# A change to a kernel

A Trainium2 kernel in raw Bass. Each change is traced through the code before it is run; then its result is given, and at the end why.

## The inputs

From the reference program:

~~~python
D_MODEL = 1024
BATCH = 1
SEQ = 1024
DEPTH = 1
DEC_BATCH = 8
DEC_SEQ = 1
PAST_LEN = 1024
PAGE_SIZE = 128
DIL_GROUPS = ((128, 1), (512, 4), (2048, 16))
N_GROUPS = len(DIL_GROUPS)
HEADS_PER_GROUP = 4
ATT_HEADS = N_GROUPS * HEADS_PER_GROUP
ATT_HEAD_DIM = 64
ATT_WIDTH = ATT_HEADS * ATT_HEAD_DIM
ATT_OUT_WIDTH = HEADS_PER_GROUP * ATT_HEAD_DIM
ALIBI_EXP = 8.0
DN_HEADS = 4
DN_HEAD_DIM = 128
DN_WIDTH = DN_HEADS * DN_HEAD_DIM
DN_CONV = 4
DN_CHUNK = 64
DT_MIN = 1e-3
DT_MAX = 1e-1
D_FF = 2816
FFN_CONV = 3
DEEPNORM_ALPHA = (2 * DEPTH) ** 0.25
DEEPNORM_BETA = (8 * DEPTH) ** -0.25
LN_EPS = 1e-5
RMS_EPS = 1e-6
OFF_DN_QKV = 3 * ATT_WIDTH
OFF_DN_Z = OFF_DN_QKV + 3 * DN_WIDTH
OFF_DN_BETA = OFF_DN_Z + DN_WIDTH
OFF_DN_A = OFF_DN_BETA + DN_HEADS
OFF_GATE = OFF_DN_A + DN_HEADS
IN_WIDTH = OFF_GATE + 2 * D_MODEL
kernel_name = 'hybrid_dilated_attn_gated_deltanet_convffn_deepnorm_step'
~~~

The reference program's inputs, by name, type and shape:

~~~text
x_prompt: float32 [1, 1024, 1024]
x_sample: float32 [8, 1, 1024]
cache_kv_w128: float32 [1, 8, 128, 2, 4, 64]
cache_kv_w512: float32 [1, 8, 512, 2, 4, 64]
cache_kv_w2048: float32 [1, 8, 1024, 2, 4, 64]
state_dn_conv: float32 [1, 8, 3, 1536]
state_dn_S: float32 [1, 8, 4, 128, 128]
state_ffn_conv: float32 [1, 8, 2, 2816]
w_in: float32 [1, 1024, 6408]
w_dn_conv: float32 [1, 4, 1536]
dn_a_log: float32 [1, 4]
dn_dt_bias: float32 [1, 4]
dn_onorm_w: float32 [1, 128]
w_att_out: float32 [1, 256, 1024]
w_dn_out: float32 [1, 512, 1024]
w_o: float32 [1, 1024, 1024]
ln1_g: float32 [1, 1024]
ln1_b: float32 [1, 1024]
w_up: float32 [1, 1024, 5632]
w_ffn_conv: float32 [1, 3, 2816]
b_ffn_conv: float32 [1, 2816]
w_down: float32 [1, 2816, 1024]
ln2_g: float32 [1, 1024]
ln2_b: float32 [1, 1024]
~~~

## The kernel

This version passes the check below. Parts that the changes do not touch are left out, as marked.

~~~python
import numpy as np
import concourse.bass as bass
from concourse import mybir
from contextlib import ExitStack
F32 = mybir.dt.float32
F32R = mybir.dt.float32r
ALU = mybir.AluOpType
ACT = mybir.ActivationFunctionType
AX = mybir.AxisListType
P = 128
D_MODEL, SEQ, SAMPLES = 1024, 1024, 8
D_FF = 2816
# ... lines 13 to 15 left out
DN_H, DN_D = 4, 128
TOK = SEQ + SAMPLES
THIRDS = 3
TW = TOK // THIRDS
# ... lines 20 to 51 left out
SPOTS, SPOT = 4, TW // 4
PAIRS = KT // 2
# ... lines 54 to 61 left out
def third(j):
    return slice(j * TW, (j + 1) * TW)
def build(nc, I, O):
    ctx = ExitStack()
    with ctx:
        def sem(name):
            return ctx.enter_context(nc.semaphore(name))
        def held(stack, name, shape, dt=F32):
            return stack.enter_context(nc.sbuf_tensor(name, shape, dt))
# ... lines 71 to 80 left out
        ident = cst[:, C_ID:C_ID + P]
# ... lines 82 to 160 left out
        late = ExitStack()
        with late:
            hh = held(late, "hh", [P, THIRDS, KT, TW], F32R)
            hl = held(late, "hl", [P, THIRDS, KT, TW], F32R)
            acc = held(late, "acc", [P, KT, TOK])
            ab = held(late, "ab", [P, 2 + TOK])
            cc = held(late, "cc", [P, TOK])
            gl = held(late, "gl", [P, TOK])
# ... lines 169 to 175 stand in the diff
            dwh = held(part, "dwh", [P, KT - 1, PIECES[-1] * P], F32R)
            dwl = held(part, "dwl", [P, KT - 1, PIECES[-1] * P], F32R)
            dws = held(part, "dws", [P, KT - 3, PIECES[-1] * P])
        U = ctx.enter_context(nc.psum_tensor("U", [P, 3, 512], F32))
        B34 = ctx.enter_context(nc.psum_tensor("B34", [P, 2, 512], F32))
        B56 = ctx.enter_context(nc.psum_tensor("B56", [P, 2, 512], F32))
# ... lines 182 to 203 left out
        sample_rows = sem("sample_rows")
        samp_in, samp_pe, samp_act, samp_dve = sem("samp_in"), sem("samp_pe"), sem("samp_act"), sem("samp_dve")
        dcst_in, dn_in, z_in, att_in = sem("dcst_in"), sem("dn_in"), sem("z_in"), sem("att_in")
        used = sem("used")
        gates_in = [sem("gates_in0"), sem("gates_in1")]
        merged, m_high, m_low, acc_in = sem("merged"), sem("m_high"), sem("m_low"), sem("acc_in")
        ln_sq, ln_sum, ln_stat, ln_var, ln_root, ln_mean, ln_wide, ln_cent, ln_aff, h_high, h_low, ln_step = (
            sem(n) for n in ("ln_sq", "ln_sum", "ln_stat", "ln_var", "ln_root", "ln_mean", "ln_wide", "ln_cent", "ln_aff",
                             "h_high", "h_low", "ln_step"))
        fstate_in, f_zero, a_taken, f_step, f_gelu, f_prod, f_high, f_low = (
            sem(n) for n in ("fstate_in", "f_zero", "a_taken", "f_step", "f_gelu", "f_prod", "f_high", "f_low"))
        y_stored, ftail_stored = sem("y_stored"), sem("ftail_stored")
        last_in = [sem(f"last_in{n}") for n in range(3)]
        ds_in, ds_pe, ds_act, ds_dve, ds_scaled, ds_prod, ds_new, ds_o = (
            sem(n) for n in ("ds_in", "ds_pe", "ds_act", "ds_dve", "ds_scaled", "ds_prod", "ds_new", "ds_o"))
# ... lines 219 to 256 left out
        class Steps:
            def __init__(self, eng, s):
                self.eng, self.s, self.base, self.n = eng, s, 0, 0
            def item(self, index, per):
                self.base, self.n, self.per = index * per, 0, per
            def link(self, ins):
                self.n += 1
                ins.then_inc(self.s, 1)
                self.eng.wait_ge(self.s, self.base + self.n)
# ... lines 266 to 321 left out
        def tiles():
            u = U_GATE + EARLY
            for i, n in enumerate(BESIDE_TILE):
# ... lines 325 to 340 left out
            return tuple(h[:, f // 2 - 1].rearrange("p k t -> p (k t)")[:, c] for h in (hh, hl))
        def last_slices():
            for j in range(THIRDS):
# ... lines 344 to 349 stand in the diff
            for n in LAST_SUMS.get(s, (s - 1,)):
                SUMMED[n] = s
        def two(q):
            return slice(2 * q, 2 * q + 2)
        def ffn_tiles(eng, f0, n):
            if f0 == 0:
                yield from peeled(0, 2)
                yield from pairs(eng, 2, n - 2)
            else:
# ... lines 359 to 364 stand in the diff
            for n in PIECES:
                yield n, f0, u0, before
                f0, u0, before = f0 + n, u0 + 2 * n + KT, before + 3 * KT
        block = ctx.enter_context(nc.Block())
        @block.sync
        def _(sp):
# ... lines 371 to 453 left out
            def decays(t):
                sp.dma_start(ET[:].rearrange("p h q -> p (h q)"), g_scr[t:t + 1, :].to_broadcast([P, DN_H * P])).then_inc(
# ... lines 456 to 509 left out
            def x_of(f, n):
                sp.dma_start(acc[:, bass.ds(f, n), :], I["xT"][:, bass.ds(f, n), :]).then_inc(acc_in, 16)
# ... lines 512 to 542 left out
            for j in range(THIRDS):
                for q in range(PAIRS):
                    sp.wait_ge(ln_aff, (THIRDS + j) * PAIRS + q + 1)
                    sp.dma_start(O["y"][:, two(q), third(j)], acc[:, two(q), third(j)]).then_inc(y_stored, 16)
            sp.wait_ge(y_stored, 16 * THIRDS * PAIRS)
# ... lines 548 to 550 left out
        def _(pool):
            def low(u, par):
                pool.wait_ge(w_hi, u + 1)
                nc.gpsimd.tensor_tensor(wl[:, par, :], stage[:, par, :], wh[:, par, :].bitcast(F32),
                                        ALU.subtract).then_inc(w_lo, 1)
# ... lines 556 to 586 left out
            def root(ln, j):
                pool.wait_ge(ln_var, ln * THIRDS + j + 1)
                nc.gpsimd.tensor_tensor(lst[0:SPOT, j, 8:12], lst[0:SPOT, j, 4:8], mhalf[0:SPOT, 0:SPOTS], ALU.pow).then_inc(
                    ln_root, 1)
            def h_lows(j, q):
                pool.wait_ge(h_high, j * PAIRS + q + 1)
                nc.gpsimd.tensor_tensor(hl[:, j, two(q), :], acc[:, two(q), third(j)], hh[:, j, two(q), :].bitcast(F32),
                                        ALU.subtract).then_inc(h_low, 1)
# ... lines 595 to 597 left out
            for f in range(2, KT):
                a, b = mix_weights(f)
                pool.wait_ge(w_hi, U_MIX + f + 1)
                nc.gpsimd.tensor_tensor(b, stage[:, f % 2, :], a.bitcast(F32), ALU.subtract).then_inc(w_lo, 1)
            root(0, 0)
            root(0, 1)
# ... lines 604 to 611 left out
            root(0, 2)
# ... lines 613 to 615 left out
            for u, par, _ in pairs(pool, U_FFN + 3, U_LAST - U_FFN - 2):
                low(u, 1 - par)
            for u in range(U_LAST + 1, UNITS):
                n = u - U_LAST - 1
                pool.wait_ge(w_hi, u + 1)
                src = stage[:, u % 2, 0:PIECES[-1] * P] if n < 2 else dws[:, n - 2, :]
                nc.gpsimd.tensor_tensor(dwl[:, n, :], src, dwh[:, n, :].bitcast(F32), ALU.subtract).then_inc(w_lo, 1)
            for j in range(THIRDS):
                root(1, j)
        @block.tensor
        def _(pe):
            def products(dst, par, j, ks, x=None, first=True, last=True):
                hi, lo = x or (xh, xl)
                for n, (k, xk) in enumerate(ks):
                    w = slice(k * P, (k + 1) * P)
                    for m, (a, b) in enumerate(((wh, hi), (wl, hi), (wh, lo))):
                        col = b[:, j, xk, :] if hi is hh else b[:, xk, third(j)]
# ... lines 633 to 644 left out
            ba_bank = (B34[0:16, 0, 0:TW], B34[0:16, 1, 0:TW], B56[0:16, 0, 0:TW])
            pe.wait_ge(wba_split, 2)
            for k in range(KT):
# ... lines 648 to 650 left out
                for j in range(THIRDS):
                    nc.tensor.matmul(ba_bank[j], wbr[:, k, :], xh[:, k, third(j)], start=first, stop=False)
                for j in range(THIRDS):
                    nc.tensor.matmul(U[:, j, 0:TW], wh[:, 0, w], xh[:, k, third(j)], start=first, stop=False)
                pe.wait_ge(w_lo, 1)
                for j in range(THIRDS):
                    nc.tensor.matmul(U[:, j, 0:TW], wl[:, 0, w], xh[:, k, third(j)], start=False, stop=False)
                pe.wait_ge(x_lo, k + 1)
                for j in range(THIRDS):
                    ins = nc.tensor.matmul(ba_bank[j], wbr[:, k, :], xl[:, k, third(j)], start=False, stop=last)
                if last:
                    ins.then_inc(ba_rows, 1)
                for j in range(THIRDS):
                    ins = nc.tensor.matmul(U[:, j, 0:TW], wh[:, 0, w], xl[:, k, third(j)], start=False, stop=last)
# ... lines 665 to 680 left out
            for b, par, g, n, prev, kind in blocks_of(pe):
# ... lines 682 to 697 left out
                for j in range(2):
                    ins = nc.tensor.transpose(B7[:, j * P:(j + 1) * P], v_st[:, j, :], ident)
# ... lines 700 to 704 left out
                for slot in range(HPG):
                    for part in range(parts):
                        c = ((slot % 2) * 2 + part) * P
                        ins = nc.tensor.transpose(B56[:, slot // 2, c:c + P], pb[:, slot, part, :], ident)
# ... lines 709 to 721 left out
            def quarter(u, par, j, c):
                if c == 0:
                    pe.wait_ge(taken, u * 3 + (j - 2))
                for m in range(4 * c, 4 * c + 4):
                    a, x = ((wh, xh), (wl, xh), (wh, xl))[m % 3]
                    k = m // 3
                    ins = nc.tensor.matmul(U[:, j, 0:TW], a[:, par, k * P:(k + 1) * P], x[:, k, third(j)],
# ... lines 729 to 825 left out
            for i, u, units in tiles():
# ... lines 827 to 867 left out
                for lv in range(LEVELS):
# ... lines 869 to 878 left out
                    elif lv == LEVELS - 2:
                        for h, n, r, c in quarter_blocks((0, 2)):
                            ins = nc.tensor.matmul(B56[QUARTER[n + 1], 1, c], Lo32[r, h, :], X[r, h, :], start=True,
                                                   stop=True)
                    else:
                        pe.wait_ge(xt_diag, i * 2 + 1)
                        for h in range(DN_H):
                            ins = nc.tensor.matmul(B56[HI, 1, h * HB:(h + 1) * HB], Loff[LO, h, :], Xw[LO, h, :],
# ... lines 887 to 892 left out
                    if lv == 5:
# ... lines 894 to 896 left out
                        for n in range(2):
                            ins = nc.tensor.transpose(B34[:, 0, n * P:(n + 1) * P], ao[:].rearrange(
                                "p h e -> p (h e)")[:, n * P:(n + 1) * P], ident)
# ... lines 900 to 906 left out
                    if lv < LEVELS - 2:
                        for h, n, r, c in quarter_blocks():
                            ins = nc.tensor.matmul(B56[r, 0, c], XTq[r, h, :], Y[r, h, :], start=True, stop=True)
# ... lines 910 to 912 left out
                    elif lv == LEVELS - 2:
                        for h, n, r, c in quarter_blocks((1,)):
                            ins = nc.tensor.matmul(B56[r, 0, c], XTq[r, h, :], Y[r, h, :], start=True, stop=True)
# ... lines 916 to 936 left out
            nc.tensor.matmul(B34[:, 1, 64:128], s64[0:64, 1, 0:1].to_broadcast([64, P]), ident[0:64, 0:64], start=True,
# ... lines 938 to 948 left out
            for n in range(8):
                h, b0 = n // 2, n % 2 * 4
                pe.wait_ge(ds_scaled, n + 1)
                bank = B56[:, n % 2, :]
                nc.tensor.matmul(bank, dcst[:, D_ONE:D_ONE + P], sdv[:, n % 2].rearrange("p i k -> p (i k)"),
                                 start=True, stop=False)
                for i in range(4):
                    col = h * SAMPLES + b0 + i
                    ins = nc.tensor.matmul(bank[:, i * P:(i + 1) * P], s64[:, 4, col:col + 1].to_broadcast([P, P]),
# ... lines 958 to 968 left out
            nc.tensor.matmul(B34[:, 1, 64:96], s64[0:32, 1, 1:2].to_broadcast([32, P]), ident[0:32, 0:32], start=True,
                             stop=True).then_inc(ds_pe, 1)
            beside.rest()
            dbank = (B34[:, 0, :], B34[:, 1, :], B56[:, 0, :])
# ... lines 973 to 981 left out
                    products(dbank[j][:, 0:TW], par, j, [(k, k) for k in range(2, 6)], (oh, ol)).then_inc(slice_done, 1)
            for f in range(2):
                branch(f, f, f == 0)
# ... lines 985 to 991 stand in the diff
                    for w in range(SPOTS):
                        a, c = j * TW + w * SPOT, 8 * j + n * SPOTS + w
# ... lines 994 to 1009 stand in the diff
                pe.wait_ge(w_lo, u + 1)
                products(U[:, j, 0:TW], par, j, ks, parts).then_inc(slice_done, 1)
            def last_later(u, n, before, last, count, read=None):
# ... lines 1013 to 1022 left out
            def mix_products(f, j, s, ks, first=True, last=True):
                a, b = mix_weights(f)
                for k in ks:
                    c = slice(k * P, (k + 1) * P)
                    for m, (w, x) in enumerate(((a, xh), (b, xh), (a, xl))):
                        ins = nc.tensor.matmul(U[:, s % 3, 0:TW], w[:, c], x[:, k, third(j)],
                                               start=first and k == ks[0] and m == 0, stop=last and k == ks[-1] and m == 2)
                return ins
            for f, j, s in mix_slices():
# ... lines 1032 to 1042 left out
                beside = {16: (ln_stats, 0), 17: (ln_stats, 1), 18: (ln_spread, 0), 19: (ln_spread, 1)}.get(s)
# ... lines 1044 to 1054 left out
            def first_tile():
                pe.wait_ge(w_lo, U_FFN + 1)
                for j in range(THIRDS):
# ... lines 1058 to 1061 left out
                    for q in range(PAIRS):
                        pe.wait_ge(h_low, j * PAIRS + q + 1)
                        ffn_slice(OPEN_A[j], 0, j, slice(2 * q, 2 * q + 2), q == 0, q == PAIRS - 1)
# ... lines 1065 to 1121 left out
        def _(act):
# ... lines 1123 to 1125 left out
            act.dma_start(bac[:], I["bac"].to_broadcast([P, 2, DN_H])).then_inc(consts_in, 16)
            def high(u, par):
                act.wait_ge(w_in[par], (u - par) * 8 + 16)
                after(act, slice_done, u * 3 - 3)
                nc.scalar.activation(wh[:, par, :], stage[:, par, :], ACT.Copy).then_inc(w_hi, 1)
            def take(u, j, dst):
                act.wait_ge(slice_done, u * 3 + (j + 1))
                nc.scalar.activation(dst, U[:, j, 0:TW], ACT.Copy).then_inc(taken, 1)
            act.wait_ge(wba_in, 16)
            nc.scalar.activation(wbr[:, :, 0:8], wba[:], ACT.Copy).then_inc(wba_split, 1)
            high(0, 0)
            for k in range(KT):
                act.wait_ge(x_in[k // 2], 16)
                nc.scalar.activation(xh[:, k, :], xraw[:, k, :], ACT.Copy).then_inc(x_hi, 1)
# ... lines 1140 to 1147 left out
            nc.scalar.activation(babuf[:, 2], babuf[:, 0], ACT.Tanh, scale=0.5).then_inc(ba_act, 1)
            nc.scalar.activation(babuf[:, 4], babuf[:, 3], ACT.Exp, scale=-1.0).then_inc(ba_act, 1)
# ... lines 1150 to 1153 left out
            for b, par, g, n, prev, kind in blocks_of(act):
# ... lines 1155 to 1167 left out
                nc.scalar.activation(vtok[:, par, :], B7[:, 0:256], ACT.Copy).then_inc(v_taken, 1)
# ... lines 1169 to 1184 left out
                nc.scalar.activation(dst, src, ACT.Copy).then_inc(pt_taken, 1)
# ... lines 1186 to 1189 left out
                if kind == "dn":
                    act.wait_ge(conv_step, f * CONV_STEPS + CONV_STEPS)
                    nc.scalar.activation(thb[:, 0:SEQ], cb[:, 0:SEQ], ACT.Tanh, scale=0.5).then_inc(conv_tanh, 1)
                elif kind == "z":
                    act.wait_ge(taken, u * 3 + 3)
                    nc.scalar.activation(thb[:], pre[:, par, 3:3 + TOK], ACT.Tanh, scale=0.5).then_inc(conv_tanh, 1)
                    if isinstance(b, int) and b == 2 * BLOCKS + 4:
                        act.wait_ge(conv_step, 12 * CONV_STEPS + SAMPLE_STEPS)
                        nc.scalar.activation(sacc[:, 1], sacc[:, 0], ACT.Tanh, scale=0.5).then_inc(sample_rows, 1)
            def start_unit(u, par):
                high(u + 1, 1 - par)
            def quarter(u, par, j, c):
                if c == 5:
# ... lines 1203 to 1205 left out
                    nc.scalar.activation(gth[:, par, third(j)], U[:, j, 0:TW], ACT.Tanh, scale=0.5).then_inc(taken, 1)
# ... lines 1207 to 1213 left out
            nc.scalar.activation(flat[:, 2048:2304], B7[0:SAMPLES, 0:256], ACT.Copy).then_inc(samp_act, 1)
            act.wait_ge(samp_act, 1)
            nc.scalar.activation(sq[:, :, 0, :], sq[:, :, 0, :], ACT.Copy, scale=HD ** -0.5).then_inc(samp_act, 1)
# ... lines 1217 to 1219 left out
            nc.scalar.activation(qb[:, 2, :], B34[:, 1, 0:256], ACT.Copy).then_inc(samp_act, 1)
# ... lines 1221 to 1230 left out
            nc.scalar.activation(oh[:, 0:2, SEQ:TOK], osp, ACT.Copy).then_inc(ao_high, 1)
# ... lines 1232 to 1237 left out
            nc.scalar.activation(onh[:], cst[:, C_ON:C_ON + 1], ACT.Copy, scale=0.5).then_inc(cf_act, 1)
            nc.scalar.activation(gT[:], B56[0:DN_H * TILES, 0, 0:P], ACT.Copy).then_inc(g_turned, 1)
# ... lines 1240 to 1246 left out
            def decayed_out(t):
                act.wait_ge(ks_done, t + 1)
                after(act, of_low, t)
                for h in range(DN_H):
                    ins = nc.scalar.activation(of[:, h, :], B34[:, 1, h * P:(h + 1) * P], ACT.Identity, bias=0.0,
                                               scale=cf[:, 1, t * DN_H + h:t * DN_H + h + 1])
                ins.then_inc(qs_taken, 1)
            def update_of(t):
                act.wait_ge(u_done, t + 1)
                nc.scalar.activation(us[:], B34[:, 0, :], ACT.Copy, scale=-1.0).then_inc(u_taken, 1)
# ... lines 1257 to 1259 left out
            def out_high(t):
                act.wait_ge(of_ready, t + 1)
                nc.scalar.activation(oh[:, 2:6, t * P:(t + 1) * P], of[:], ACT.Copy).then_inc(of_high, 1)
# ... lines 1263 to 1265 left out
            for i, u, units in tiles():
                beside = Beside(u, u % 2, units, quarter, start_unit)
                f_turn, f_keys, f_mask, f_x, f_level, f_scan = FILLS[units]
                if i < TILES:
                    act.wait_ge(front_done, i * 4 + 1)
                    nc.scalar.activation(sqk[:].rearrange("p h k -> p (h k)"), B7[:, :], ACT.Square, scale=0.5).then_inc(
# ... lines 1272 to 1285 left out
                nc.scalar.activation(sqq[:].rearrange("p h k -> p (h k)"), B56[:, 0, :], ACT.Square, scale=0.5).then_inc(
# ... lines 1287 to 1292 left out
                nc.scalar.activation(X[:], four(B56[:, 0, 0:4 * QB]), ACT.Copy).then_inc(x_taken, 1)
                beside.run(f_x)
                for lv in range(LEVELS):
                    act.wait_ge(y_done, i * LEVELS + (lv + 1))
                    if lv < LEVELS - 1:
                        nc.scalar.activation(Y[:], four(B56[:, 1, 0:4 * QB]), ACT.Copy).then_inc(y_taken, 1)
                    else:
                        nc.scalar.activation(Yw[HI], four(B56[HI, 1, 0:4 * HB]), ACT.Copy).then_inc(y_taken, 1)
                    if lv == LEVELS - 2:
# ... lines 1302 to 1304 left out
                        for n in range(2):
                            nc.scalar.activation(Xw[QUARTER[n], :, n * QB:(n + 1) * QB], X[QUARTER[n]], ACT.Copy)
                        for n in (2, 3):
                            ins = nc.scalar.activation(XTf[QUARTER[n], :, n * QB:(n + 1) * QB], XTq[QUARTER[n]], ACT.Copy)
                        ins.then_inc(xt_diag, 1)
                        for n in (0, 1):
                            ins = nc.scalar.activation(XTf[QUARTER[n], :, n * QB:(n + 1) * QB], XTq[QUARTER[n]], ACT.Copy)
# ... lines 1312 to 1325 left out
                nc.scalar.activation(oh[:, 0:2, i * P:(i + 1) * P], B34[:, 0, 0:256].rearrange(
                    "p (n k) -> p n k", n=2), ACT.Copy).then_inc(ao_high, 1)
# ... lines 1328 to 1334 left out
            nc.scalar.activation(s64[:, 0, :], sin[:, 0:8, :].rearrange("p h b -> p (h b)"), ACT.Square,
                                 scale=0.5).then_inc(ds_act, 1)
# ... lines 1337 to 1341 left out
            nc.scalar.activation(oh[:, 2:6, SEQ:TOK], sof[:], ACT.Copy).then_inc(of_high, 1)
            def merge_high(f):
                for j in range(THIRDS):
                    act.wait_ge(merged, f * 3 + (j + 1))
                    nc.scalar.activation(xh[:, bass.ds(f, 1), third(j)].squeeze(1), cc[:, third(j)], ACT.Copy,
                                         scale=0.5).then_inc(m_high, 1)
            for f, par, _ in pairs(act, 0, KT):
                high(f + (U_BRANCH + 1), 1 - par)
                merge_high(f)
            def square(f, j, s, count):
                act.wait_ge(used, count)
                dst = power[:, third(j)] if f == 0 else ab[:, s % 3 * TW:(s % 3 + 1) * TW]
                nc.scalar.activation(dst, acc[:, f, third(j)], ACT.Square).then_inc(ln_sq, 1)
            def affine(ln, j, q):
                act.wait_ge(ln_cent, (ln * THIRDS + j) * PAIRS + q + 1)
                for f in (2 * q, 2 * q + 1):
                    g, b = (C_G1, C_B1) if ln == 0 else (C_G2, C_B2)
                    ins = nc.scalar.activation(acc[:, f, third(j)], acc[:, f, third(j)], ACT.Identity,
                                               bias=cst[:, b + f:b + f + 1], scale=cst[:, g + f:g + f + 1])
                ins.then_inc(ln_aff, 1)
                if ln == 0:
                    act.wait_ge(ln_aff, j * PAIRS + q + 1)
                    act.wait_ge(slice_done, MIX_SLICE + 2 * KT + 4 + 2 * j)
                    nc.scalar.activation(hh[:, j, two(q), :], acc[:, two(q), third(j)], ACT.Copy).then_inc(h_high, 1)
            def mix_high(f):
                act.wait_ge(w_in[f % 2], (U_MIX + f - f % 2) * 8 + 16)
                nc.scalar.activation(mix_weights(f)[0], stage[:, f % 2, :], ACT.Copy).then_inc(w_hi, 1)
            def ffn_high(n):
                act.wait_ge(w_in[n], U_FFN * 8 + 16)
                act.wait_ge(slice_done, MIX_SLICE + 2 * KT + n + 1)
                nc.scalar.activation(wh[:, n, :], stage[:, n, :], ACT.Copy).then_inc(w_hi, 1)
# ... lines 1373 to 1375 left out
            for f, j, s in mix_slices():
# ... lines 1377 to 1381 left out
                for pair in MIX_PAIRS.get(s - 2, ()):
                    affine(0, *pair)
            for pair in ((1, 1), (1, 2), (1, 3)):
                affine(0, *pair)
            def open_copy(j):
                act.wait_ge(slice_done, U_FFN * 3 + 2 * j + 1)
                nc.scalar.activation(ab[:, 2 + j * TW:2 + (j + 1) * TW], OPEN_A[j], ACT.Copy).then_inc(a_taken, 1)
            open_copy(0)
            for q in range(PAIRS - 1):
                affine(0, 2, q)
            open_copy(1)
            affine(0, 2, PAIRS - 1)
            open_copy(2)
            for n, f0, u0, before in pieces():
                for p, par, i in ffn_tiles(act, f0, n):
# ... lines 1397 to 1400 left out
                    for j in range(0 if opening(f0, p) else THIRDS):
                        act.wait_ge(slice_done, u * 3 + (j + 1))
                        nc.scalar.activation(ab[:, 2 + j * TW:2 + (j + 1) * TW], U[:, j, 0:TW], ACT.Copy).then_inc(
# ... lines 1404 to 1409 left out
                    for j in range(THIRDS):
                        act.wait_ge(f_prod, F * 3 + (THIRDS + j + 1))
                        nc.scalar.activation(xh[:, bass.ds(p, 1), third(j)].squeeze(1), cc[:, third(j)],
                                             ACT.Copy).then_inc(f_high, 1)
# ... lines 1414 to 1418 left out
            for u in range(U_LAST + 1, UNITS):
# ... lines 1420 to 1424 left out
                src = stage[:, u % 2, 0:PIECES[-1] * P] if n < 2 else dws[:, n - 2, :]
                nc.scalar.activation(dwh[:, n, :], src, ACT.Copy).then_inc(w_hi, 1)
            act.wait_ge(f_low, FT)
# ... lines 1428 to 1434 stand in the diff
                affine(1, 2, q)
        @block.vector
        def _(dve):
            nc.vector.memset(pre[:, 0, 0:3], 0.0).then_inc(zeroed, 1)
            nc.vector.memset(pre[:, 1, 0:3], 0.0).then_inc(conv_out, 1)
# ... lines 1440 to 1442 left out
            nc.vector.tensor_tensor(wbr[:, :, 8:16], wba[:], wbr[:, :, 0:8].bitcast(F32), ALU.subtract).then_inc(
                wba_split, 1)
            for k in range(KT):
                dve.wait_ge(x_hi, k + 1)
                nc.vector.tensor_tensor(xl[:, k, :], xraw[:, k, :], xh[:, k, :].bitcast(F32),
                                        ALU.subtract).then_inc(x_lo, 1)
            dve.wait_ge(ba_rows, 1)
            for j in range(THIRDS):
                src = (B34[0:16, 0, 0:TW], B34[0:16, 1, 0:TW], B56[0:16, 0, 0:TW])[j]
                ins = nc.vector.tensor_copy(cb[0:16, third(j)], src)
# ... lines 1453 to 1463 left out
            st.link(nc.vector.tensor_tensor(babuf[:, 1], babuf[:, 1], bac[:, 1, :].unsqueeze(1).to_broadcast(
# ... lines 1465 to 1474 left out
            st.link(nc.vector.scalar_tensor_tensor(babuf[:, 1], babuf[:, 1], -1.0, bac[:, 0, :].unsqueeze(1)
                                                   .to_broadcast([P, 9, DN_H]), ALU.mult, ALU.mult))
# ... lines 1477 to 1481 left out
            def sample_conv():
                tap = lambda i: cst[:, C_DNW:C_FFW].rearrange("p (f i) -> p f i", i=4)[:, :, i].unsqueeze(2).to_broadcast(
# ... lines 1484 to 1489 left out
            for b, par, g, n, prev, kind in blocks_of(dve):
# ... lines 1491 to 1495 left out
                for dst, tile, scale in ((q_st[:], 0, HD ** -0.5), (k_st[:, par], 2, 1.0)):
                    ins = nc.vector.tensor_scalar(packed(dst, g), cols(qkv[:, t + tile:t + tile + 2, 0:SEQ], g, n),
                                                  scale, None, ALU.mult)
# ... lines 1499 to 1597 left out
            nc.vector.tensor_tensor(ol[:, 0:2, SEQ:TOK], B34[:, 1, 0:2 * SAMPLES].rearrange("p (n b) -> p n b", n=2),
                                    oh[:, 0:2, SEQ:TOK].bitcast(F32), ALU.subtract).then_inc(ao_low, 1)
# ... lines 1600 to 1602 left out
            nc.vector.tensor_tensor(cf[:, 3, 0:32], B7[:, 32:64], cf[:, 0, 0:32], ALU.subtract).then_inc(cf_dve, 1)
# ... lines 1604 to 1658 left out
            def residual(t):
# ... lines 1660 to 1662 left out
                nc.vector.tensor_tensor(heads4(us[:]), heads4(us[:]), vp[:, t % 2], ALU.subtract).then_inc(r_ready, 1)
# ... lines 1664 to 1683 left out
            def out_low(t):
                dve.wait_ge(of_high, t + 1)
                nc.vector.tensor_tensor(ol[:, 2:6, t * P:(t + 1) * P], of[:], oh[:, 2:6, t * P:(t + 1) * P].bitcast(F32),
                                        ALU.subtract).then_inc(of_low, 1)
            decay_rows(0)
            for i, _, _ in tiles():
# ... lines 1690 to 1707 left out
                for lv in range(LEVELS):
# ... lines 1709 to 1711 left out
                    if lv < LEVELS - 1:
                        dve.wait_ge(z_done, i * (LEVELS - 1) + (lv + 1))
                        if lv < LEVELS - 2:
                            nc.vector.tensor_tensor(X[:], X[:], four(B56[:, 0, 0:4 * QB]), ALU.add).then_inc(x_added, 1)
                        else:
                            r = QUARTER[1]
                            nc.vector.tensor_copy(Xw[r, :, 0:QB], four(B56[r, 0, 0:4 * QB])).then_inc(x_added, 1)
# ... lines 1719 to 1730 left out
                    if lv == 0:
# ... lines 1732 to 1737 left out
                        nc.vector.tensor_tensor(amx[:, 1:4, :], abuf[:, :, :, 65], amx[:, 0, :].unsqueeze(1)
                                                .to_broadcast([P, 3, 4]), ALU.subtract).then_inc(ae_ready, 1)
# ... lines 1740 to 1742 left out
                    if lv == 2:
                        dve.wait_ge(ae_exp, i + 1)
                        w3 = amx[:, 1:4, :].unsqueeze(3).to_broadcast([P, 3, 4, 65])
# ... lines 1746 to 1750 left out
                    if lv == 3:
# ... lines 1752 to 1756 left out
                        nc.vector.tensor_tensor(ao[:], abuf[:, 0, :, 0:64], amx[:, 4, :].unsqueeze(2).to_broadcast(
# ... lines 1758 to 1763 left out
                nc.vector.tensor_tensor(ol[:, 0:2, i * P:(i + 1) * P], B34[:, 0, 0:256].rearrange(
                    "p (n k) -> p n k", n=2), oh[:, 0:2, i * P:(i + 1) * P].bitcast(F32), ALU.subtract).then_inc(ao_low, 1)
# ... lines 1766 to 1768 left out
            by_b = lambda ap: ap.unsqueeze(1).to_broadcast([SAMPLES, SAMPLES, DN_H])
            eye8 = ident[0:SAMPLES, 0:SAMPLES].unsqueeze(2).to_broadcast([SAMPLES, SAMPLES, DN_H])
# ... lines 1771 to 1785 left out
            across = lambda ap: ap.unsqueeze(2).to_broadcast([P, 4, P])
# ... lines 1787 to 1790 left out
            def decayed(n):
# ... lines 1792 to 1794 left out
                nc.vector.tensor_tensor(sdv[:, n % 2], same(ident), by(5, 0), ALU.mult).then_inc(ds_scaled, 1)
            decayed(0)
            for n in range(8):
# ... lines 1798 to 1801 left out
                st.link(nc.vector.tensor_tensor(sdv[:, n % 2], heads4(B56[:, n % 2, :]), by(4, 32), ALU.mult))
# ... lines 1803 to 1814 left out
            nc.vector.tensor_tensor(ol[:, 2:6, SEQ:TOK], sof[:], oh[:, 2:6, SEQ:TOK].bitcast(F32),
                                    ALU.subtract).then_inc(of_low, 1)
            dbank = (B34[:, 0, :], B34[:, 1, :], B56[:, 0, :])
            dve.wait_ge(state_stored, 16 * (1 + DN_H))
            dve.wait_ge(of_low, TILES + 1)
            for f, par, i in pairs(dve, 0, KT):
                dve.wait_ge(gates_in[par], (f - par) * 8 + 16)
                after(dve, m_low, f * 3)
                for j in range(THIRDS):
                    dve.wait_ge(slice_done, (f + U_BRANCH) * 3 + (j + 1))
                    nc.vector.scalar_tensor_tensor(cc[:, third(j)], gates[:, par, 0, third(j)], 1.0,
                                                   U[:, j, 0:TW], ALU.add, ALU.mult)
                    dve.wait_ge(merged, f * 3 + j)
                    nc.vector.scalar_tensor_tensor(mt, gates[:, par, 1, third(j)], 1.0,
                                                   dbank[j][:, 0:TW], ALU.add, ALU.mult).then_inc(used, 1)
                    dve.wait_ge(used, f * 3 + (j + 1))
                    nc.vector.tensor_tensor(cc[:, third(j)], cc[:, third(j)], mt, ALU.add).then_inc(merged, 1)
                for j in range(THIRDS):
                    dve.wait_ge(m_high, f * 3 + (j + 1))
                    x = (slice(None), bass.ds(f, 1), third(j))
# ... lines 1835 to 1841 stand in the diff
                dve.wait_ge(used, count)
                a, t, p = acc[:, f, third(j)], total[:, third(j)], power[:, third(j)]
                ls.link(nc.vector.tensor_tensor(t, acc[:, 0, third(j)] if f == 1 else t, a, ALU.add))
                dve.wait_ge(ln_sq, squares)
                ins = nc.vector.tensor_tensor(p, p, ab[:, s % 3 * TW:(s % 3 + 1) * TW], ALU.add)
                if f == KT - 1:
                    ins.then_inc(ln_sum, 1)
                else:
# ... lines 1850 to 1869 stand in the diff
                if s in (17, 18):
                    ln_moments(0, s - 17)
# ... lines 1872 to 1879 stand in the diff
            ln_moments(0, 2)
# ... lines 1881 to 1887 stand in the diff
            dve.wait_ge(fstate_in, 16)
            dve.wait_ge(f_zero, 1)
            for n, f0, u0, before in pieces():
                for p, par, i in ffn_tiles(dve, f0, n):
# ... lines 1892 to 1910 left out
                    for j in range(THIRDS):
                        dve.wait_ge(slice_done, u * 3 + (2 * j + 2 if opening(f0, p) else 3 + j + 1))
                        g = OPEN_B[j] if opening(f0, p) else U[:, j, 0:TW]
                        nc.vector.tensor_tensor(cc[:, third(j)], gl[:, third(j)], g, ALU.mult).then_inc(f_prod, 1)
                    dve.wait_ge(f_high, F * 3 + 3)
                    x = (slice(None), bass.ds(p, 1), slice(None))
                    nc.vector.tensor_tensor(xl[x].squeeze(1), cc[:], xh[x].squeeze(1).bitcast(F32),
                                            ALU.subtract).then_inc(f_low, 1)
                if f0 + n == FT:
                    break
                for f, par, i in pairs(dve, 0, KT):
                    for j in range(THIRDS):
                        dve.wait_ge(slice_done, (f + (u0 + 2 * n)) * 3 + (j + 1))
                        a = acc[:, bass.ds(f, 1), third(j)].squeeze(1)
                        nc.vector.scalar_tensor_tensor(a, a, ALPHA if f0 == 0 else 1.0, U[:, j, 0:TW], ALU.mult,
                                                       ALU.add).then_inc(used, 1)
                dve.wait_ge(used, before + 3 * KT)
            for j, f, s in last_slices():
                dve.wait_ge(slice_done, 3 * U_LAST + s + 1)
# ... lines 1930 to 1937 stand in the diff
                for pair in LAST_PAIRS.get(s, ()):
# ... lines 1939 to 1947 stand in the diff
    out = {}
    xs = np.concatenate([g("x_prompt")[0], g("x_sample")[:, 0]], 0)
    out["xT"] = np.ascontiguousarray(xs.T.reshape(KT, P, TOK).transpose(1, 0, 2))
# ... lines 1951 to 1966 left out
    for i in range(KT):
        put(win, 0, KT, OFF_GATE + i * P)
        put(win, 0, KT, OFF_GATE + D_MODEL + i * P)
# ... lines 1970 to 1994 left out
    cst[:, C_INV] = 1.0 / D_MODEL
# ... lines 1996 to 2003 left out
    for grp, (win_, d) in enumerate(DIL):
# ... lines 2005 to 2014 left out
    for grp, name in enumerate(("cache_kv_w128", "cache_kv_w512", "cache_kv_w2048")):
# ... lines 2016 to 2041 left out
def gather(r):
    y = r["y"].transpose(2, 1, 0).reshape(TOK, D_MODEL)
# ... lines 2044 to 2062 left out
    ins = {name[3:]: nc.dram_tensor(name, a.shape, mybir.dt.from_np(a.dtype), kind="ExternalInput").ap()
           for name, a in arrays.items()}
# ... lines 2065 to 2069 left out
~~~

## The check

Each version is built for the chip and then run in the instruction-level simulator with its race detector on. The run must end, and the outputs must be finite and agree with the reference within bounds. A version can fail by a data race, a semaphore race, a deadlock, NaN or inf, wrong values, a read of memory that it has not written, or a refusal by the build. The simulator fills memory that was never written with NaN and refuses most reads of bytes that still belong to an earlier tile.

## Change 1, to the kernel above

~~~diff
--- before.py
+++ after.py
@@ -169,7 +169,8 @@
             fstate = held(late, "fstate", [P, FT, SAMPLES, 2])
             ftails = held(late, "ftails", [P, FT, 10])
             fs_pad = held(late, "fs_pad", [P, 1])
-            lst = held(late, "lst", [P, THIRDS, 16])
+            lst = held(late, "lst", [P, THIRDS, 12])
+            inv = held(late, "inv", [P, P])
             mt = ab[:, 0:TW]
             total, power = cc, gl
         with ExitStack() as part:
@@ -344,6 +345,8 @@
                 for f in range(KT):
                     yield j, f, j * KT + f
         LAST_PAIRS = {13: ((0, 0),), 14: ((0, 1),), 16: ((0, 2), (0, 3)), 19: ((1, 0),), 20: ((1, 1),), 21: ((1, 2),)}
+        LAST_AFFINE = {14: ((0, 0),), 15: ((0, 1),), 17: ((0, 2), (0, 3)), 20: ((1, 0),), 21: ((1, 1),), 22: ((1, 2),)}
+        LN_CENTRED = (PAIRS, THIRDS * PAIRS + PAIRS)
         LAST_SUMS = {5: (0, 1), 6: (2, 3), 7: (4, 5), 8: (6, 7), 15: (14, 15), 16: (), 22: (21, 22), 23: (23,)}
         SUMMED = {}
         for s in range(5, 3 * KT):
@@ -359,6 +362,7 @@
                 yield from pairs(eng, 0, n)
         def opening(f0, p):
             return f0 == 0 and isinstance(p, int) and p == 0
+        LN_BANKS = ((B34[:, 0, :], B34[:, 1, :]), (B56[:, 0, :], B56[:, 1, :]), (B34[:, 0, :], B34[:, 1, :]))
         OPEN_A, OPEN_B = (U[:, 0, 0:TW], U[:, 2, 0:TW], U[:, 0, 0:TW]), (U[:, 1, 0:TW], B7[:, 0:TW], U[:, 2, 0:TW])
         def pieces():
             f0, u0, before = 0, U_FFN, 3 * (U_FFN - U_BRANCH)
@@ -985,7 +989,7 @@
             for f, par, _ in pairs(pe, 2, KT - 2):
                 branch(f, par, False)
             pe.wait_ge(m_low, 3 * KT - 3)
-            spread = ((B34[:, 0, :], B34[:, 1, :]), (B56[:, 0, :], B56[:, 1, :]), (B34[:, 0, :], B34[:, 1, :]))
+            spread = LN_BANKS
             def ln_stats(ln, j):
                 pe.wait_ge(ln_sum, ln * THIRDS + j + 1)
                 for n, src in enumerate((total, power)):
@@ -994,16 +998,15 @@
                         ins = nc.tensor.matmul(B7[0:SPOT, c:c + 1], src[:, a:a + SPOT], cst[:, C_INV:C_INV + 1],
                                                start=True, stop=True)
                 ins.then_inc(ln_stat, 1)
+                if j == 2:
+                    pe.wait_ge(ln_cent, LN_CENTRED[ln])
+                nc.tensor.matmul(spread[j][0][:, 0:TW], inv[:], total[:, third(j)], start=True, stop=True).then_inc(ln_mean, 1)
             def ln_spread(ln, j):
-                if j == 2:
-                    pe.wait_ge(ln_cent, ln * THIRDS * PAIRS + PAIRS)
-                for n, ready in enumerate((ln_root, ln_mean)):
-                    pe.wait_ge(ready, ln * THIRDS + j + 1)
-                    for w in range(SPOTS):
-                        c = 8 + n * SPOTS + w
-                        ins = nc.tensor.matmul(spread[j][n][:, w * SPOT:(w + 1) * SPOT],
-                                               lst[0:SPOT, j, c:c + 1].to_broadcast([SPOT, P]), ident[0:SPOT, 0:SPOT],
-                                               start=True, stop=True)
+                pe.wait_ge(ln_root, ln * THIRDS + j + 1)
+                for w in range(SPOTS):
+                    ins = nc.tensor.matmul(spread[j][1][:, w * SPOT:(w + 1) * SPOT],
+                                           lst[0:SPOT, j, 8 + w:9 + w].to_broadcast([SPOT, P]), ident[0:SPOT, 0:SPOT],
+                                           start=True, stop=True)
                 ins.then_inc(ln_wide, 1)
             def from_used(u, par, j, n, parts, ks):
                 pe.wait_ge(used, n)
@@ -1428,7 +1431,7 @@
             for j, f, s in last_slices():
                 n = s if f < 4 else max(s, SUMMED[s - 3] + 1)
                 square(f, j, s, LAST_USED - 3 * KT + n + 1)
-                for pair in LAST_PAIRS.get(s - 1, ()):
+                for pair in LAST_AFFINE.get(s, ()):
                     affine(1, *pair)
             affine(1, 1, PAIRS - 1)
             for q in range(PAIRS):
@@ -1835,7 +1838,7 @@
                     nc.vector.scalar_tensor_tensor(xl[x].squeeze(1), cc[:, third(j)], 0.5, xh[x].squeeze(1).bitcast(F32),
                                                    ALU.mult, ALU.subtract).then_inc(m_low, 1)
             ls = Steps(dve, ln_step)
-            spread = ((B34[:, 0, :], B34[:, 1, :]), (B56[:, 0, :], B56[:, 1, :]), (B34[:, 0, :], B34[:, 1, :]))
+            spread = LN_BANKS
             def ln_sums(f, j, s, count, squares):
                 if f == 0:
                     return
@@ -1850,20 +1853,24 @@
                     ls.link(ins)
             def ln_moments(ln, j):
                 dve.wait_ge(ln_stat, ln * THIRDS + j + 1)
-                mean, var, scratch = lst[0:SPOT, j, 0:4], lst[0:SPOT, j, 4:8], lst[0:SPOT, j, 12:16]
+                mean, var, scratch = lst[0:SPOT, j, 0:4], lst[0:SPOT, j, 4:8], lst[0:SPOT, j, 8:12]
                 ls.link(nc.vector.tensor_copy(lst[0:SPOT, j, 0:8], B7[0:SPOT, 8 * j:8 * j + 8]))
                 ls.link(nc.vector.tensor_tensor(scratch, mean, mean, ALU.mult))
                 nc.vector.scalar_tensor_tensor(var, var, LN_EPS, scratch, ALU.add, ALU.subtract).then_inc(ln_var, 1)
-            def ln_means(ln, j):
-                dve.wait_ge(ln_root, ln * THIRDS + j + 1)
-                nc.vector.tensor_tensor(lst[0:SPOT, j, 12:16], lst[0:SPOT, j, 0:4], lst[0:SPOT, j, 8:12],
-                                        ALU.mult).then_inc(ln_mean, 1)
-            def ln_centre(ln, j, q):
+            def spread_of(ln, j, n):
+                return spread[j][n][:, 0:TW].unsqueeze(1).to_broadcast([P, 2, TW])
+            def ln_shift(ln, j, q):
+                dve.wait_ge(ln_mean, ln * THIRDS + j + 1)
+                a = acc[:, two(q), third(j)]
+                ls.link(nc.vector.tensor_tensor(a, a, spread_of(ln, j, 0), ALU.subtract))
+            def ln_scale(ln, j, q):
                 dve.wait_ge(ln_wide, ln * THIRDS + j + 1)
                 a = acc[:, two(q), third(j)]
-                r, m = (bank[:, 0:TW].unsqueeze(1).to_broadcast([P, 2, TW]) for bank in spread[j])
-                ls.link(nc.vector.tensor_tensor(a, a, r, ALU.mult))
-                nc.vector.tensor_tensor(a, a, m, ALU.subtract).then_inc(ln_cent, 1)
+                nc.vector.tensor_tensor(a, a, spread_of(ln, j, 1), ALU.mult).then_inc(ln_cent, 1)
+            def ln_centre(ln, j, q):
+                ln_shift(ln, j, q)
+                ln_scale(ln, j, q)
+            nc.vector.memset(inv[:], 1.0 / D_MODEL)
             dve.wait_ge(acc_in, 16 * (KT - 1))
             for f, j, s in mix_slices():
                 dve.wait_ge(slice_done, MIX_SLICE + s + 1)
@@ -1872,8 +1879,6 @@
                 a = acc[:, f, third(j)]
                 nc.vector.scalar_tensor_tensor(a, a, ALPHA, U[:, s % 3, 0:TW], ALU.mult, ALU.add).then_inc(used, 1)
                 ln_sums(f, j, s, MIX_USED + s + 1, s + 1)
-                if s in (17, 18):
-                    ln_means(0, s - 17)
                 for pair in MIX_PAIRS.get(s, ()):
                     ln_centre(0, *pair)
             ln_centre(0, 1, 2)
@@ -1881,7 +1886,6 @@
             ln_centre(0, 1, 3)
             nc.vector.memset(ab[:, 0:2], 0.0).then_inc(f_zero, 1)
             nc.vector.memset(fs_pad[:], 0.0).then_inc(f_prod, THIRDS)
-            ln_means(0, 2)
             for q in range(PAIRS):
                 ln_centre(0, 2, q)
             fs = Steps(dve, f_step)
@@ -1930,8 +1934,6 @@
                 a = acc[:, f, third(j)]
                 if s in (10, 17):
                     ln_moments(1, s // 16)
-                if s in (11, 18):
-                    ln_means(1, s // 16)
                 nc.vector.tensor_tensor(a, a, U[:, s % 3, 0:TW], ALU.add).then_inc(used, 1)
                 for n in LAST_SUMS.get(s, (s - 1,) if s > 5 else ()):
                     ln_sums(n % KT, n // KT, n, LAST_USED - 3 * KT + n + 1, THIRDS * KT + n + 1)
@@ -1939,9 +1941,10 @@
                     ln_centre(1, *pair)
             ln_centre(1, 1, PAIRS - 1)
             ln_moments(1, 2)
-            ln_means(1, 2)
             for q in range(PAIRS):
-                ln_centre(1, 2, q)
+                ln_shift(1, 2, q)
+            for q in range(PAIRS):
+                ln_scale(1, 2, q)
 def layout(x):
     f = np.float32
     g = lambda n: np.asarray(x[n])
~~~

### Trace

1. The hunks, in order:
   - `lst` goes from 16 to 12 columns per third, and a new SBUF buffer `inv` [128,128] F32 is added.
   - `LAST_AFFINE` and `LN_CENTRED` are added as Python constants.
   - `LN_BANKS` names the B34/B56 bank pairs.
   - PE's `spread` is renamed to it.
   - `ln_stats` gains a `ln_cent` wait for j=2 and a matmul of `inv` and `total` into `spread[j][0]`, which increments `ln_mean`.
   - `ln_spread` writes only `spread[j][1]` and drops its `ln_mean` and `ln_cent` waits.
   - ACT uses `LAST_AFFINE`.
   - DVE moves `scratch` to `lst` columns 8:12, removes `ln_means`, splits the centring into `ln_shift` and `ln_scale`, and memsets `inv`.
   - The `ln_means` calls go from the mix loop, the tail of layer norm 0, the last slices and the tail of layer norm 1. The final third shifts all four pairs before it scales any.

2. Arithmetic. The old form was x·r − (mean·r); the new one is (x − mean)·r. `total[:, third(j)]` holds per-partition sums over the eight f. With every `inv` entry 1/1024, `inv.T @ total` gives, in each of 128 output partitions, the column sum over partitions divided by 1024, which is the mean over D_MODEL per token. 1/1024 is exact in fp32. The output is [128, 344] fp32 = 1376 B in one 2 KiB bank. `ln_scale` multiplies by `spread[j][1]`, built from `lst` 8..11, where Pool's `root` writes. Values agree with the old form up to rounding.

3. Is `inv` written before PE reads it? The memset carries no increment. PE's first read is in `ln_stats(0, 0)`, after `pe.wait_ge(ln_sum, 1)`, and `ln_sum` is raised by a later DVE instruction. The Trainium skill's PSUM page calls the VectorE queue strict FIFO, and its page on VectorE says the next op waits for the pipeline to empty, with a tail hazard only for an immediate unsynchronised reader. Here many DVE instructions and `ls.link` waits lie between. The passing code also publishes an increment-less write of `cc` through the later `used` increment. The read is ordered.

4. Can the memset of `inv` strike an older owner of those bytes? `inv` lies at the end of `late`, whose region may overlay earlier buffers; those allocations are left out. Before the memset DVE has waited for `state_stored`, for `of_low` at `TILES + 1`, and for every branch slice and `m_high`. That covers PE's branch reads, ACT's merge work and the state stores. Other early DMA lines are not printed. `part` restarts where `late` did: 19·512·n bytes for piece width n, against 66048 bytes of `hh` plus `hl`, with `acc`, `ab`, `cc` and `gl` in between before `inv` is reached. No printed line shows an overlap in time. The two buffers' own sizes grow by 512 − 48 = 464 bytes per partition; the total cannot be formed.

5. `scratch` now shares columns 8:12 with root's output. Within one third: DVE writes scratch (linked), reads it in the `var` op, and that op raises `ln_var`; Pool waits for `ln_var` before writing 8:12. Across norms: `ln_moments(1, 0)` overwrites the roots of norm 0. PE read them in `ln_spread(0, 0)`, which raised `ln_wide` to 1, and DVE waited for that in `ln_scale(0, 0, q)`. Pool's own write is ordered by `ln_root` to PE and then `ln_wide`. The three thirds behave alike. No conflict.

6. Removed waits. `ln_means` waited on `ln_root` and raised `ln_mean`. PE still waits on `ln_root` itself in `ln_spread`. `ln_mean` is now raised only by PE, once per `ln_stats`: values 1,2,3 in norm 0 and 4,5,6 in norm 1. DVE waits for `ln * THIRDS + j + 1`, the same numbers. One producer in order, so no semaphore race.

7. Does `ln_shift` change `acc` too early? ACT's squares read `acc`. `ln_mean` follows PE's wait on `ln_sum`, and the f=7 increment of `ln_sum` comes after `dve.wait_ge(ln_sq, squares)`. Thus all squares of that third have finished. The last `total` add is linked before that same increment, so the mean matmul sees a complete sum.

8. Who overwrites `total` (`cc`) under the new matmul? In norm 0 the next writer of `cc` in view is the FFN on DVE, after `ln_centre(0, 2, q)` has waited for `ln_mean` ≥ 3. Norm 1 builds each third of `total` separately, so the matmul of third 0 does not touch the columns being summed for the others.

9. PSUM banks. Third 0 uses B34 banks 0 and 1, third 1 uses B56 0 and 1, third 2 uses B34 again. `ln_stats(0, 0)` writes B34 bank 0 where `dbank[0]` stood; DVE's last read of it in the merge precedes `ln_sum`=1. `ln_stats(0, 1)` into B56 bank 0 is covered likewise. For j=2, `pe.wait_ge(ln_cent, 4)` sits before the matmul: all four pairs of third 0 are scaled, so both B34 banks are free. `ln_spread(0, 2)` into B34 bank 1 follows on the PE queue. DVE may then be shifting from bank 0 while PE writes bank 1, which are different banks. Norm 1: `LN_CENTRED[1]` = 4 + 12 = 16, equal to the old 1·12 + 4; third 0's earlier use ended before `ln_sum`=4. No bank is shared.

10. Could the earlier `ln_cent` wait deadlock? `ln_stats(0, 2)` first needs `ln_sum` 3, raised at the last mix slice. Third 0's pairs need only `ln_stats(0,0)` at s=16 and `ln_spread(0,0)` at s=18, earlier on PE. `ln_stat` is raised before the new wait, so `ln_moments(0, 2)`, placed between the centrings of third 1, is not held by it. In norm 1, `LAST_PAIRS` finishes third 0 at s=16, well before the sum of third 2 at s=23. PE's calls in that stretch are left out, but third 0 must already have been spread for DVE to get there. The cycle does not form.

11. Counts on ACT. `LAST_AFFINE` is `LAST_PAIRS` shifted by one: 13→14, 14→15, 16→17, 19→20, 20→21, 21→22. The old `.get(s - 1)` gave exactly these. `ln_cent` is raised only in `ln_scale`, in the order q = 0..3 per third, so `affine(1, 2, q)` waits for 21..24 and gets the right pair.

12. Final third. Four linked shifts precede four scales, and each link waits for its own completion, so every scale reads a finished shift. `ls` still counts one link per centring.

13. Operands. Each DVE instruction has one PSUM input and SBUF for the rest. The mean matmul is fp32 by fp32, 128 by 344. `ln_spread` has the old operand forms.

14. Weighing. No fault shows in the printed lines. The riskiest new access is PE's write of B34 bank 0 for the last third, closed by `pe.wait_ge(ln_cent, LN_CENTRED[ln])`; next is the memset of `inv`, published by `ln_sum`. What remains open is the space total and the unseen early owner of `inv`'s bytes. The version is expected to pass.

Verdict before the run: it passes the check (chance of passing: 87 in 100).

### Result

The version passed the check.

## Why change 1 passed

A near version failed with a data race:

~~~text
PsumBankConflict: PSUM bank conflict (core 0): Activation READ(B34) and the earlier DVE READ(B34) both use PSUM bank 3, partitions 0-31, and nothing orders them: the earlier instruction is DVE instruction #1566 and engine Activation is only synchronized with DVE instructions through #1562.
Prior Instruction I-16513 : DVE TensorTensor wait:S[ln_mean]>=6 out=[dt.float32@acc_set+688:[[8256, 128], [1032, 2], [1, 344]]] in=[dt.float32@acc_set+688:[[8256, 128], [1032, 2], [1, 344]], dt.float32@B34_set:[[1024, 128], [0, 2], [1, 344]]] op=AluOpType.subtract  update:S[ln_step]++1
[cut]
~~~

From that version to this one (the hunks that bear on the fault; 4 others are left out):

~~~diff
--- before.py
+++ after.py
@@ -1450,7 +1435,4 @@
                     affine(1, *pair)
             affine(1, 1, PAIRS - 1)
-            for n, ready in ((0, ln_mean), (1, ln_wide)):
-                act.wait_ge(ready, 2 * THIRDS)
-                nc.scalar.activation((total, power)[n][:, third(2)], LN_BANKS[2][n][:, 0:TW], ACT.Copy).then_inc(ln_copied, 1)
             for q in range(PAIRS):
                 affine(1, 2, q)
@@ -1960,7 +1942,7 @@
             ln_centre(1, 1, PAIRS - 1)
             ln_moments(1, 2)
-            for q in range(PAIRS - 1):
+            for q in range(PAIRS):
                 ln_shift(1, 2, q)
-            for q in range(PAIRS - 1):
+            for q in range(PAIRS):
                 ln_scale(1, 2, q)
 def layout(x):
~~~

After the change, `spread[2][0]` is B34's first bank. PE fills it once `pe.wait_ge(ln_cent, LN_CENTRED[ln])` passes at 4 or 16, when third 0's four pairs have been scaled. In norm 1, third 0's own mean matmul reuses the first B34 bank, which third 2 of norm 0 read. Those reads precede `ln_sum` 4 on DVE. After each fill, the printed readers of these layer-norm banks are DVE's `ln_shift` and `ln_scale`; ACT's `affine` waits for `ln_cent` and reads `acc` in SBUF.

The near version added an ACT copy of `LN_BANKS[2][n]` behind `act.wait_ge(ready, 2 * THIRDS)`. For n = 0 that is `ln_mean` 6, the very value on which DVE's `ln_shift(1, 2, 0)` starts, so both engines could read bank 3 together. The message fits: ACT knew DVE through #1562, the last `ln_scale` of third 1; three instructions of `ln_moments(1, 2)` follow, and #1566 is the first shift.

The deciding rule is in the message and in the Trainium skill's PSUM page: two engines on one bank and quadrant need an order, reads against reads included. This version removes the copy and DVE handles all four pairs.

On a chip. No chip run of this version is shown, and a pass in the simulator leaves that open.

The trace in hindsight. Step 9 decided it, by following who fills and who reads B34 and B56; step 10 showed that the new `ln_cent` wait forms no cycle. Step 3 is false in "a tail hazard only for an immediate unsynchronised reader": the Trainium skill's VectorE page also reports a `[P,1]` statistic read stale in every element. The memset of `inv` stays ordered, since its reader is PE behind a later `ln_sum`. Steps 4, 8 and 10 rest partly on left-out lines: earlier owners of the bytes of `inv`, the FFN's writes to `cc`, and PE's calls in the last slices. The pass settles these doubts and the space total for the simulator and the build only.

To carry over. When a layer-norm step puts a new reader on a PSUM bank, list every engine that reads that bank after the same semaphore value; two readers of one bank and quadrant on different engines released by one matmul increment need an order between them, even though neither writes.
